# A change to a kernel

A Trainium2 kernel in raw Bass. Each change is traced through the code before it is run; then its result is given, and at the end why.

## The inputs

From the reference program:

~~~python
D_MODEL = 1024
BATCH = 1
SEQ = 512
DEPTH = 1
HEAD_DIM = 64
NA_HEADS = 8
NA_WIDTH = NA_HEADS * HEAD_DIM
NA_ROWS = 8
NA_COLS = 16
GRID_W = 64
DIL_PAIRS = ((128, 1), (512, 4), (2048, 16))
NB_GROUPS = len(DIL_PAIRS)
NB_HEADS_PER_GROUP = 4
NB_HEADS = NB_GROUPS * NB_HEADS_PER_GROUP
NB_WIDTH = NB_HEADS * HEAD_DIM
ALIBI_MAX_EXP = 8.0
LOCAL_QBLOCK = 64
D_FF = 2816
N_IN = 3 * NA_WIDTH + 3 * NB_WIDTH + 2 * D_MODEL
NORM_EPS = 1e-6
ATTN_SCALE = HEAD_DIM ** -0.5
DEPTH_2 = 2
PLE_DIM = 256
ROPE_THETA = 10000.0
EPS = 1e-6
NEG_INF = -1e30
A_HEADS = 8
A_KV_GROUPS = 2
A_CMP_LEN = 32
A_CMP_STRIDE = 16
A_CMP_HIDDEN = 256
A_SEL_LEN = 64
A_TOPK = 16
A_WINDOW = 512
A_Q_CHUNK = 128
A_FORCE_BONUS = 1e4
B_HEADS = 8
B_KV_HEADS = 2
B_WINDOW = 128
B_BLOCK = 128
C_HEADS = 8
C_Q_RANK = 256
C_KV_RANK = 256
C_NOPE = 64
C_ROPE = 32
C_V = 64
C_Q_BLOCK = 128
D_FF_2 = int(math.ceil(8 * D_MODEL / 3 / 256)) * 256
A_Q = A_HEADS * HEAD_DIM
A_KV = A_KV_GROUPS * HEAD_DIM
def setup_inputs(seed=0):
    out = dict(first_inputs(seed))
    for name, value in second_inputs(seed + 1).items():
        if name != "x":
            out[name + "_2"] = value
    return out
def setup_inputs(seed=0):
    import zlib
    import numpy as np
    out = dict(_drawn_inputs(seed))
    spreads = {}
    factors = {'ffn2_post_g': 3.46,
     'mix_norm_2': 4.234,
     'a_cmp_pos_k_2': 8.0,
     'b_sinks_2': 8.0,
     'c_q_norm_2': 8.0,
     'c_kv_norm_2': 8.0,
     'ple_norm_2': 7.033}
    for name, (base, spread) in spreads.items():
        noise = np.random.default_rng([zlib.crc32(name.encode()), seed]).standard_normal(out[name].shape)
        drawn = base * np.exp(spread * noise) if base else spread * noise
        out[name] = jnp.asarray(drawn.astype(out[name].dtype))
    for name, factor in factors.items():
        out[name] = (out[name] * factor).astype(out[name].dtype)
    return out
~~~

## The kernel

This version passes the check below. Parts that the changes do not touch are left out, as marked.

~~~python
from contextlib import ExitStack
import numpy as np
import concourse.bass as bass
from concourse import mybir
F32 = mybir.dt.float32
F32R = mybir.dt.float32r
I32 = mybir.dt.int32
ALU = mybir.AluOpType
ACT = mybir.ActivationFunctionType
AX = mybir.AxisListType.X
T = 512
DM = 1024
KC = 8
FF = 2816
FC = 22
EPS = 1e-6
NEG = -1e30
BIG = 3e38
BASE = 16512
K = 1024
# ... lines 21 to 35 left out
NRAW, NSPL, NMISC, NSWAP = 3, 4, 12, 4
# ... lines 37 to 39 left out
    def then_inc(self, *a):
        return self
    def wait_ge(self, *a):
        return self
    def matmul(self, *a, **k):
        return self
# ... lines 46 to 53 left out
    def tensor_tensor(self, *a, **k):
        return self
    def tensor_scalar(self, *a, **k):
        return self
# ... lines 58 to 76 left out
    def wait_ge(self, *events):
        for ev in events:
            if ev is None or (self.dry and not isinstance(ev, list)):
                continue
            if isinstance(ev, list):
                self.wait_ge(*ev)
                continue
            for sem, v in self.at[ev]:
                if v > self.met.get(sem, 0):
                    self.met[sem] = v
                    self.eng.wait_ge(self.sems[sem], v)
    def then_inc(self, ins, sem, *events):
        self.count[sem] += 1
        for ev in events:
            self.at[ev] = [(sem, self.count[sem])]
        return ins.then_inc(self.sems[sem], 1)
# ... lines 93 to 95 left out
    def __init__(self, bufs, oldest=False):
        self.bufs = bufs
        self.given = [0] * len(bufs) if oldest else None
        self.gives = 0
        self.free = [[] for _ in bufs]
        self.n = 0
        self.out = set()
    def take(self):
        while self.n % len(self.bufs) in self.out:
            assert len(self.out) < len(self.bufs)
            self.n += 1
        if self.given:
            self.n = min((k for k in range(len(self.bufs)) if k not in self.out), key=lambda k: self.given[k])
        i = self.n % len(self.bufs)
        self.n += 1
        self.out.add(i)
        return i, self.bufs[i], self.free[i]
    def give(self, i, *events):
        self.free[i] = list(events)
        self.gives += 1
        if self.given:
            self.given[i] = self.gives
        self.out.remove(i)
class Plan:
# ... lines 120 to 135 left out
        self.split_to = -1
# ... lines 137 to 140 left out
    def step(self, kind, **k):
        k["kind"], k["n"] = kind, len(self.steps)
        self.steps.append(k)
        return k["n"]
# ... lines 145 to 149 left out
    def landing(self, sem):
        self.landed[sem] = self.landed.get(sem, 0) + 16
        ev = ("land", sem, self.landed[sem])
        self.at[ev] = [(sem, self.landed[sem])]
        return ev
# ... lines 155 to 157 left out
        before = ("land", sem, self.landed[sem]) if sem in self.landed else None
# ... lines 159 to 173 left out
        self.xT = t([128, KC, T], 0)
# ... lines 175 to 180 left out
        self.gn = t([128, len(GAINS), KC], o)
        self.gcn = t([128, 8], o + 416)
        self.gh = t([128, 2, KC], o + 448)
        self.ones = t([128, 128], o + 512)
        self.acc = t([128, T], o + 1024)
        self.rstd = t([128, T], o + 3 * K)
        self.st = t([128, 256], o + 5 * K)
        self.tmp = Ring([t([128, T], o + (6 + 2 * i + 2 * (i > 5)) * K) for i in range(7)])
        assert o + 22 * K + BASE <= 229368
        self.Sr = Ring([t([128, T], RA + (78 + 2 * i) * K) for i in range(5)] + [t([128, T], o + 18 * K)])
        banks = [self.nc.alloc_psum_tensor(f"bk{i}", [128, T], F32) for i in range(8)]
        self.PB = Ring(banks[0:4])
        self.OB = Ring(banks[4:8], oldest=True)
        self.half = self.st[:, 240:248]
        self.vt = self.st[:, 232:240]
        self.nv = self.st[:, 248:256]
        self.acc_free = None
        self.acc_tok = None
        self.last_square = None
        self.v_free = None
        self.v_tok = None
        self.rf_tok = None
        self.nv_tok = None
        self.oT_free = None
    def unit(self, name, m, c0, n, ahead=2):
        u = len(self.units)
        self.units.append((name, m, c0, n))
        self.split_to = max(self.split_to, u + ahead)
        return u, self.spl[u % NSPL][:, 0, 0:n], self.spl[u % NSPL][:, 1, 0:n]
    def stream(self, ahead, on=("act", "dve")):
        u = len(self.units) - 1
        self.step("stream", load_to=u + ahead + 2, split_to=u + ahead, on=on)
    def dense(self, parts, xs, M=128, ring=None):
        b, bank, bt = (ring or self.PB).take()
# ... lines 215 to 221 left out
    def abreast(self, names, xs, cut=1):
# ... lines 223 to 249 left out
    def square_in(self, src, first, *t, on="pool"):
        if first:
            n = self.step("square", src=src, q=None, f=self.acc_free, t=list(t))
            return (n, "a"), (n, "a")
        i, q, f = self.tmp.take()
        n = self.step("square", src=src, q=q, f=f, t=list(t), acc_t=self.acc_tok, on=on)
        if on == "sums":
            self.last_square = (i, q, (n, "a"))
            return self.acc_tok, (n, "a")
        self.tmp.give(i, (n, "p"))
        return (n, "p"), (n, "a")
    def rms(self, width, tok, dst, free, n=4, squares=(), summed=None):
        got, held = [], []
        summed = [] if summed is None else summed
        def first():
            b, bank, bt = self.PB.take()
            late, self.last_square = (None if squares else self.last_square), None
            s = self.step("var", bank=bank, bt=bt, tok=tok, cols=n, width=width, v_free=self.v_free,
                          accs=squares or [[self.acc]], late=late and late[1:])
            if late:
                self.tmp.give(late[0], (s, "pe"))
            summed.append((s, "pe"))
            if not squares:
                self.acc_free = (s, "pe")
            held.append((b, bank, (s, "d")))
            self.sums_bank = held[-1]
            self.v_tok = (s, "p")
        def second(nv=0, dst=dst, at=0):
            b, bank, bt = held.pop() if held else self.PB.take()
            s = self.step("rstd", bank=bank, bt=bt, dst=dst, free=free, v=self.v_tok, nv=nv, at=at, behind=None)
            self.v_free = [(s, "pe"), (s, "nv")] if nv else (s, "pe")
            self.PB.give(b, (s, "a"))
            got.append((s, "a"))
            return s, bank
        return first, second, got
# ... lines 285 to 290 left out
        first, second, got = self.rms(DM, self.acc_tok, self.rstd[:], self.vec_now(), n=n)
# ... lines 292 to 319 left out
    def embed(self, l, m0, ps_at, w_at, free, raw_at=None):
        ps = self.tile([128, 2, 2, T], ps_at, F32R)
        ws = self.tile([128, 2, 2, 2, 256], w_at, F32R)
        raw, ready, sums = [], [], {}
# ... lines 324 to 346 left out
            n = self.step("dense", bank=bank[:], bt=bt, parts=[(None, tiles)], load_to=-1, split_to=-1)
# ... lines 348 to 357 left out
    def postnorm(self, gain, ft, xt, gi, product, store, n=4):
        first, second, got = self.rms(DM, self.acc_tok, self.rstd[:], self.vec_now())
        self.stream(4, on=("act",))
# ... lines 361 to 363 left out
        self.stream(4, on=("dve",))
# ... lines 365 to 393 left out
        free = self.now()
# ... lines 395 to 540 left out
    def gates(self, name, ms, H, sooner=()):
# ... lines 542 to 560 left out
            n = self.step("dense", bank=bank[:], bt=bt, parts=[(u, tiles[2 * k:2 * k + 2])], load_to=u + 4, split_to=u + 2,
                          first=k == 0, last=k == 3)
# ... lines 563 to 590 left out
        for half in (0, 1):
# ... lines 592 to 612 left out
    def project(self, name, m, xs, dst, free, view=lambda a: a, M=128):
        return self.evacuate(self.PB, *self.dense([(name, m, 0, list(range(8)))], xs, M), dst, free, view=view, M=M)
    def evacuate(self, ring, b, bank, tok, dst, free, view=lambda a: a, M=128):
# ... lines 616 to 625 left out
    def tokens_first(self, name, ncol, per, xs, dst, free, toks_of=None, nk=8, by=None):
# ... lines 627 to 629 left out
        for k0 in range(0, nk, per):
            u, wh, wl = self.unit(name, 0, k0 * ncol, per * ncol)
            ws = []
            for j in range(per):
                xh, xl, xt = xs(k0 + j)
# ... lines 635 to 643 left out
    def go(self):
        D, tile, RA = self.D, self.tile, self.RA
        tmp, PB, OB, st = self.tmp, self.PB, self.OB, self.st
# ... lines 647 to 650 left out
        xt = [self.landing(f"x{c}") for c in range(KC)]
# ... lines 652 to 654 left out
        self.one_tok, self.half_tok, self.gh_tok = ("one", "half", "gh")
        b, bank, _ = OB.take()
# ... lines 657 to 659 left out
        for c in range(KC):
            ht.append(self.gained(0, c, xt[c]))
            if c in START:
# ... lines 663 to 669 stand in the diff
        post, ft = self.add_post(free)
        fetch, halves, product, store = self.embed(0, 0, 40 * K, 32 * K, free)
        self.down("f1_d", FC, xs, post, early=True, at=((2, fetch), (4, halves)))
        xt, ht = self.postnorm(lambda c: self.gh[:, 0, c:c + 1], ft, xt, 2, product, store)
        H = self.hs(ht)
        fr = self.now()
# ... lines 676 to 708 left out
        for h in range(8):
            for qt in range(4):
# ... lines 711 to 715 left out
                def done(t, es, h=h, qt=qt):
# ... lines 717 to 722 left out
                na_us.append(dict(
                    half=h % 2, most=2, w=256, q=lambda h=h, qt=qt, p0=p0: qa[p0:p0 + 64, h // 2, qt * 128:(qt + 1) * 128],
# ... lines 725 to 727 left out
                    scale=0.125, nm=nm(qt * 8 + h), sm=sm(qt * 8 + h), open=opn, done=done,
# ... lines 729 to 736 left out
        fr = self.now()
# ... lines 738 to 748 left out
        for g in range(3):
# ... lines 750 to 769 left out
            for t, hh in order:
# ... lines 771 to 793 left out
                us.append(dict(
                    half=hh % 2, most=4, w=(b - a) * 128,
# ... lines 796 to 800 left out
                    vt=lambda v_t=v_t: v_t, o=lambda t=t, hh=hh, obk=obk: head_out(obk[t][1], hh),
                    sms=dil_cols(S_SM, t, hh), rss=dil_cols(S_RS, t, hh), ot=lambda t=t, obk=obk: obk[t][2]))
            back = [lambda: there.extend(self.gate_back("ga", m) for m in range(2))]
# ... lines 804 to 808 left out
        def sums(n=n):
# ... lines 810 to 812 left out
        fr = self.now()
# ... lines 814 to 831 left out
        free = self.now()
# ... lines 833 to 835 left out
        xt, ht = self.postnorm(lambda c: self.gn[:, 3, c:c + 1], ft, xt, 4, product, store)
        xs = self.ffn("f2", ht, wide=2)
        free = self.now()
        post, ft = self.add_post(free)
        fetch, halves, product, store = self.embed(1, 0, 40 * K, 32 * K, free)
        self.down("f2_d", FC, xs, post, early=True, at=((2, fetch), (4, halves)))
# ... lines 842 to 866 stand in the diff
        rp = self.st[:, 0:63]
        z = (self.step("zero", dst=rp, t=self.now()), "d")
        z = self.load(rp[:, 16:47], D["rpb"], z)
# ... lines 870 to 872 left out
    def rope_tables(self):
# ... lines 874 to 884 left out
        done = []
# ... lines 886 to 903 left out
    def merge(self, mg, fr, branches, group, hooks=None, view=None, there=()):
        toks = [None] * KC
        back = Ring([self.tile([128, T], self.RA + (80 + 2 * i) * K) for i in range(4)])
        back.free = [[fr] for _ in range(4)]
        order = [(m0, n, m) for m0 in range(0, KC, group) for n in range(len(branches)) for m in range(m0, m0 + group)]
        got = []
        def fetch(j):
            if j < len(order):
                _, n, m = order[j]
# ... lines 913 to 944 left out
    def rope(self, bank, b, tok, parts, cs, sn, tr, free, normed=False, then=None, later=False, done=None, rows=(0, 128)):
# ... lines 946 to 955 left out
        before = ("land", sem, self.landed[sem]) if sem in self.landed else None
        r0, r1 = rows
        pairs = [(slice(r0, r1, 2), slice(r0 + 1, r1, 2)), (slice(r0 + 1, r1, 2), slice(r0, r1, 2))]
        for _ in pairs:
# ... lines 960 to 976 left out
    def layer(self, L, xt, ht):
        D, tile, RA = self.D, self.tile, self.RA
        tmp, PB, OB, st = self.tmp, self.PB, self.OB, self.st
        nm, sm, columns, cn = self.nm, self.sm, self.columns, self.cn
        H = self.hs(ht)
        fr = self.now()
        s_ = str(L)
# ... lines 984 to 1026 left out
        def roped(name, m, dst, fr=fr, then=None):
            b, bank, tok = self.dense([(name, m, 0, list(range(8)))], H)
            res = []
            def fn():
                if not rr_t:
                    turned_tables()
                parts = dst if then is not None else [(dst, 0, 128)]
# ... lines 1034 to 1067 left out
        def heads_in(m, later=False, between=None):
            width = 256 if m % 2 else 384
            u, wh, wl = self.unit("cup" + s_, m, 0, 2 * width)
            res = []
            for n, x in ((1, 1), (0, 0), (0, 2))[:width // 128]:
                b, bank, bt = PB.take()
                tiles = []
                for c in range(2):
# ... lines 1076 to 1082 stand in the diff
            def turning():
                places = to_place[m // 2] = []
                def rotated(d):
                    for f in places:
                        f(d)
                    places[:] = [d]
                b, bank, tok = res[2]
                self.rope(bank, b, tok, [(pe[m // 2], 0, 128)], rt_[:, 2, :], rt_[:, 3, :], r_t[2:4], [fr, idle], later=later,
                          done=rotated)
            got = []
            for R, (b, bank, tok) in ((kf, res[0]), (qf, res[1])):
                took = [R[j].take() for j in range(2)]
                w = []
                if later and R is qf:
                    k = self.step("rows", dst=[took[j][1][64 * j:64 * j + 64, :] for j in range(2)],
                                  src=[bank[64 * j:64 * j + 64, :] for j in range(2)],
                                  t=[tok, took[0][2], took[1][2], fr, idle])
                    w = [(k, "d")] * 2
                for j in range(2 - len(w)):
                    k = self.step("copied", dst=took[j][1][64 * j:64 * j + 64, :], src=bank[64 * j:64 * j + 64, :],
                                  t=[tok, took[j][2], fr, idle])
# ... lines 1104 to 1109 stand in the diff
            qt2 = []
            def place(d):
                rows = ((32, 64), (0, 96))[m % 2]
                k = self.step("rows", dst=[tq[1 - j][1][32 + 32 * j:64 + 32 * j, :] for j in range(2)],
                              src=[pe[m // 2][rows[j]:rows[j] + 32, :] for j in range(2)],
# ... lines 1115 to 1132 left out
        for h, qt in [(hp + 4 * j, qt) for hp in range(4) for qt in (0, 2, 1, 3) for j in range(2)]:
# ... lines 1134 to 1143 left out
            def done(t, es, h=h, qt=qt):
# ... lines 1145 to 1160 left out
        fr = self.now()
# ... lines 1162 to 1173 left out
        for qt in range(4):
            for h in range(8):
# ... lines 1176 to 1180 left out
                def done(tok, es, qt=qt, h=h):
# ... lines 1182 to 1190 left out
                us.append(dict(
                    half=h // 4, most=4 if qt == 0 else 2, w=(qt + 1 - a) * 128,
# ... lines 1193 to 1198 left out
                    vt=lambda: v_t, o=lambda qt=qt, h=h: half_out(obk[qt][1], h), extra=extra,
                    sms=columns(S_SM, qt * 8 + h, 1), rss=columns(S_RS, qt * 8 + h, 1), ot=lambda qt=qt: obk[qt][2]))
        k2 = [tile([128, 2, 2, 560], RA + int(o_ * K), F32R) for o_ in (32, 52)]
        w2 = tile([128, 2, 192], RA + 41 * K)
# ... lines 1203 to 1205 left out
        def keys(kv, fr):
# ... lines 1207 to 1214 left out
                kt2[kv].extend(w_)
                return w_[0] + w_[1]
            if kv == 0:
# ... lines 1218 to 1223 stand in the diff
                tmp.give(i, *put(r_, d))
            for g in range(2):
                for p0, sh in ((0, 0), (64, 1)):
# ... lines 1227 to 1231 left out
        fr = self.now()
# ... lines 1233 to 1238 left out
        def squeeze(kv, half):
# ... lines 1240 to 1242 left out
            for j4 in (2 * half, 2 * half + 1):
                u, wh, wl = self.unit("cw1" + s_, kv, j4 * 1024, 1024)
                ws = []
                for jj in range(4):
                    j = j4 * 4 + jj
                    xh, xl = (k2[kv][:, p, :, :].rearrange("p g t -> p (g t)")[:, 2 * j:2 * j + 1089:16] for p in range(2))
# ... lines 1249 to 1256 left out
            def flip():
                i2, yy, f2 = tmp.take()
                b2, bank2, bt2 = OB.take()
                k = self.step("gelu", t=(c, "a"), bank=bank2, bt=bt2,
                              hb=st[:, 160 + 2 * kv:162 + 2 * kv], x=xx, y=yy, f2=f2,
                              h=hids[kv][:].rearrange("p c g n -> p c (g n)")[:, :, 0:69], free=fr)
                OB.give(b2, (k, "b", 1))
                tmp.give(i, (k, "d"))
                tmp.give(i2, (k, "d"))
                hid_t.append((k, "d"))
# ... lines 1267 to 1284 left out
        b, bank, bt = OB.take()
# ... lines 1286 to 1291 left out
        def crossing(hs, last):
            return self.step("cmp_cross", banks=[g[1] for g in got], bts=[g[2] for g in got], qq=qq, qt_=list(qt_), kcm=kcm,
                             kc_t=kc_t, dst=cross, hs=hs, last=last)
        crossing((2, 3, 0), False)
# ... lines 1296 to 1305 stand in the diff
        sg = tile([128, 4, 24], RA + 45 * K)
        sgs = tile([128, 4, 24], RA + 55 * K)
        n = self.step("gates", sg=sg, sgs=sgs, src=va[:, :, 384:408], t=[fr2, v_t])
# ... lines 1309 to 1314 left out
        for qt in range(4):
            for kind in range(2):
                for h in range(8):
# ... lines 1318 to 1352 left out
                    def later(qt=qt, kind=kind, h=h, f_=cmp_scores):
# ... lines 1354 to 1357 left out
                    def done(tok, es, qt=qt, kind=kind, h=h):
# ... lines 1359 to 1382 left out
        fr = self.now()
# ... lines 1384 to 1400 left out
        post, xt, ht = residual(7 + 3 * L, xt)
# ... lines 1402 to 1404 left out
        post, xt, ht = residual(8 + 3 * L, xt)
        self.down("f3" + s_ + "_d", FC, xs, post)
        self.factor()
        H = self.hs(ht)
        fr = self.now()
        if L == 0:
            fetch, halves, product, store = self.embed(1, 4, RA, RA + 8 * K, fr, raw_at=RA + 16 * K)
        new, back, due, ht = [], {}, [], []
        if L == 1:
            self.goal, self.goal_t = tile([128, KC, T], RA), []
        def squares():
            for f in due:
                f()
            due.clear()
# ... lines 1419 to 1422 left out
        def gate(m, bg, gb, tg):
            i, s, f = tmp.take()
            io, o, to = back[m]
            k = self.step("gated", g=gb, tg=tg, o=o, to=to, s=s, f=f, r=self.rf_tok, sum=None)
            PB.give(bg, (k, "g"))
            tmp.give(io, (k, "o"))
            n = self.step("ple", m=m, s=s, t=[(k, "o"), xt[m]])
# ... lines 1430 to 1436 stand in the diff
                                  scale=self.gn[:, 12, m:m + 1])
                    self.goal_t.append((k, "a"))
# ... lines 1439 to 1446 stand in the diff
            if L == 0 and m == 5:
                halves()
            squares()
            if L == 0 and m == KC - 1:
                for j in range(4):
                    product(j)
                ht = [self.gained(9, c, list(new[c]), tg) for c in range(3)]
            if self.factor_due:
                self.late.append(lambda a=(m, bg, gb, tg): gate(*a))
# ... lines 1456 to 1464 stand in the diff
            xt = [[a, b] for a, b in zip(xt, ht)]
            for j in range(4):
                store(j)
            self.factor()
        return xt, ht
# ... lines 1470 to 1487 left out
    src = bank[0:4, 0:256].rearrange("p (k c) -> p k c", k=2)
# ... lines 1489 to 1491 left out
def tensor(e, P):
    pe = e.eng
    def three(o, wh, wl, xh, xl, start, stop):
        pe.matmul(o, wh, xh, start=start, stop=False)
        pe.matmul(o, wh, xl, start=False, stop=False)
        return pe.matmul(o, wl, xh, start=False, stop=stop)
    for s in P.steps:
        kind, n = s["kind"], s["n"]
        if kind == "here":
            e.here((n, "pe"))
        elif kind == "idle_products":
            e.wait_ge(P.one_tok)
            for _ in range(12):
                pe.matmul(s["bank"], P.ones[:], P.ones[:], start=True, stop=True)
        elif kind == "dense":
            e.wait_ge(s["bt"])
            for i, (u, tiles) in enumerate(s["parts"]):
                if u is not None:
                    e.wait_ge(("hi", u), ("lo", u))
                for j, (wh, wl, xh, xl, xt) in enumerate(tiles):
                    e.wait_ge(xt)
                    end = j == len(tiles) - 1
                    last = end and s.get("last", True)
                    ins = three(s["bank"], wh, wl, xh, xl, i == 0 and j == 0 and s.get("first", True),
# ... lines 1516 to 1521 stand in the diff
                u, *planes = s["us"][k][c // per]
                xh, xl, xt = s["xs"][c]
                e.wait_ge(("hi", u), ("lo", u), xt, s["bts"][k])
                wh, wl = (w[:, c % per * 128:(c % per + 1) * 128] for w in planes)
                ins = three(s["banks"][k][:], wh, wl, xh, xl, c == 0, c == KC - 1)
                if c == KC - 1:
                    e.then_inc(ins, "sums", ("used", u), (n, "pe", k))
                elif c % per == per - 1:
                    e.then_inc(ins, "sums", ("used", u))
        elif kind == "tokens":
            u = s["u"]
            e.wait_ge(("hi", u), ("lo", u))
            for i, w in enumerate(s["ws"]):
                e.wait_ge(w["xt"])
                first, last = w["k"] == 0, w["k"] == s["nk"] - 1
                for t in range(4):
                    e.wait_ge(s["bts"][t])
# ... lines 1539 to 1542 left out
                    if t == 3 and i == len(s["ws"]) - 1:
                        e.then_inc(ins, "sums", ("used", u), (n, "pe", t))
                    elif last:
                        e.then_inc(ins, "sums", (n, "pe", t))
        elif kind == "var":
            e.wait_ge(s["bt"], s["tok"], P.one_tok)
# ... lines 1549 to 1560 left out
            e.then_inc(ins, "stats", (n, "pe"))
        elif kind == "flip":
            e.wait_ge(*s["bts"], P.c_tok)
# ... lines 1564 to 1641 left out
        elif kind == "cmp_v":
# ... lines 1643 to 1646 left out
            e.then_inc(ins, "stats", (n, "pe"))
        elif kind == "cmp_cross":
            e.wait_ge(*s["bts"], s["kc_t"])
# ... lines 1650 to 1672 left out
        elif kind == "cmp_value":
            e.wait_ge(s["bt"], s["t"], s["vc_t"])
# ... lines 1675 to 1679 left out
def scalar(e, P):
    act = e.eng
    def halves(s):
        while e.parted <= min(s["split_to"], len(P.units) - 1):
# ... lines 1684 to 1688 left out
            e.then_inc(act.copy(P.spl[u % NSPL][:, 0, 0:n], P.raw[u % NRAW][:, 0:n]), "halves", ("hi", u))
            e.parted += 1
    for s in P.steps:
# ... lines 1692 to 1698 stand in the diff
                halves(s)
        elif kind == "tokens":
            halves(s)
# ... lines 1702 to 1710 left out
        elif kind == "gain":
            e.wait_ge(s["t"], P.g_tok)
            gi, c = s["gi"], s["c"]
            e.then_inc(act.activation(P.hT[:, 0, c, :], P.xT[:, c, :], ACT.Copy, scale=P.gn[:, gi, c:c + 1]), "acts", (n, "a"))
# ... lines 1715 to 1724 left out
        elif kind == "swiglu":
            for w in s["ws"]:
                e.wait_ge((n, "g", w["j"]), w["fe"])
                e.then_inc(act.activation(w["e"][:], w["s"][:], ACT.Tanh, scale=0.5), "acts", (n, "t", w["j"]))
            for w in s["ws"]:
                e.wait_ge((n, "p", w["j"]), s["free"])
                e.then_inc(act.copy(w["hi"], w["s"][:]), "acts", (n, "a", w["j"]))
        elif kind == "split":
            e.wait_ge(s["t"])
            e.then_inc(act.copy(s["hi"], s["src"]), "acts", (n, "a"))
        elif kind == "score":
            for j, b in enumerate(s["bs"]):
                for i, w in enumerate(b["ws"]):
                    S = b["S"][:, w["at"]:w["at"] + w["w"]]
                    e.wait_ge((n, "m", j, i))
                    e.then_inc(act.activation(S, S, ACT.Exp, bias=w["nm"], scale=-1.0, accum_out=w["sm"]), "exps", (n, "e", j, i))
# ... lines 1741 to 1777 left out
        elif kind == "copied":
            e.wait_ge(s["t"])
            e.then_inc(act.activation(s["dst"], s["src"], ACT.Square if s.get("square") else ACT.Copy, scale=s.get("scale", 1.0)),
                       "acts", (n, "a"))
        elif kind == "leave":
            e.wait_ge(s["v"], s["done"], s["f"])
            e.then_inc(act.activation(s["rows"][:, 0, :], s["banks"][0][:], ACT.Copy, scale=P.vt[:, s["t"]:s["t"] + 1]),
                       "acts", (n, 0))
        elif kind == "gelu":
            e.wait_ge((n, "y"))
            y = s["y"][:, 0:140].rearrange("p (c n) -> p c n", c=2)[:, :, 0:69]
            e.then_inc(act.activation(y, y, ACT.Tanh, scale=0.7978845608028654), "acts", (n, "t"))
        elif kind == "cmp_cross":
            if s["last"]:
                e.wait_ge((n, "pe", 0))
                e.then_inc(act.copy(s["dst"][:, 0, :], s["banks"][0][:]), "acts", (n, "a"))
# ... lines 1794 to 1801 left out
        elif kind == "gates":
            e.wait_ge(s["t"])
            e.then_inc(act.activation(s["sg"][:], s["src"], ACT.Tanh, scale=0.5), "acts", (n, "a"))
# ... lines 1805 to 1808 left out
def vector(e, P):
    dve = e.eng
    def rests(s):
        while e.parted <= min(s["split_to"], len(P.units) - 1):
            u = e.parted
            n = P.units[u][3]
            e.wait_ge(("hi", u))
            hi, lo = (P.spl[u % NSPL][:, p, 0:n] for p in range(2))
            e.then_inc(dve.tensor_tensor(lo, P.raw[u % NRAW][:, 0:n], hi.bitcast(F32), ALU.subtract), "rests", ("lo", u))
            e.parted += 1
    def vec(ins, *events):
        return e.then_inc(ins, "vecs", *events)
    for s in P.steps:
        kind, n = s["kind"], s["n"]
        if kind == "here":
            e.here((n, "dve"))
        elif kind == "begin":
            vec(dve.memset(P.ones[:], 1.0), P.one_tok)
            vec(dve.memset(P.half, -0.5), P.half_tok)
# ... lines 1828 to 1834 stand in the diff
                rests(s)
        elif kind == "square":
            if s["q"] is not None and s["on"] == "dve":
                e.wait_ge((n, "a"), s["acc_t"])
                vec(dve.tensor_tensor(P.acc[:], P.acc[:], s["q"][:], ALU.add), (n, "p"))
        elif kind == "gain":
            gi, c = s["gi"], s["c"]
            e.wait_ge((n, "a"), s["t"], s["low"], P.g_tok)
            vec(dve.scalar_tensor_tensor(P.hT[:, 1, c, :], P.xT[:, c, :], P.gn[:, gi, c:c + 1], P.hT[:, 0, c, :].bitcast(F32),
                                         ALU.mult, ALU.subtract), (n, "d"))
        elif kind == "var":
# ... lines 1846 to 1851 stand in the diff
                vec(dve.tensor_copy(P.nv[:, 0:s["nv"]], P.vt[:, 0:s["nv"]]), (n, "nv"))
        elif kind == "by_rstd":
            e.wait_ge(s["r"], s["t"])
            vec(dve.tensor_tensor(s["dst"], s["src"], s.get("rs", P.rstd[0:s["dst"].shape[0], :]), ALU.mult), (n, "d"))
# ... lines 1856 to 1862 left out
        elif kind == "swiglu":
            for w in s["ws"]:
                e.wait_ge(w["tg"], w["f"], s["r"])
# ... lines 1866 to 1877 left out
                vec(dve.tensor_tensor(w["lo"], w["s"][:], w["hi"].bitcast(F32), ALU.subtract), (n, "d", w["j"]))
        elif kind == "split":
            e.wait_ge((n, "a"), s["t"])
            vec(dve.tensor_tensor(s["lo"], s["src"], s["hi"].bitcast(F32), ALU.subtract), (n, "d"))
        elif kind == "score":
            for j, b in enumerate(s["bs"]):
                e.wait_ge((n, "pe", j), b["f"])
                for i, w in enumerate(b["ws"]):
                    c, k = w["at"], w["w"]
                    e.wait_ge(w["tt"])
                    e.then_inc(dve.tensor_tensor_reduce(b["S"][:, c:c + k], b["bank"][:, c:c + k], w["table"], -w["scale"],
# ... lines 1889 to 1920 left out
        elif kind in ("zero", "ones"):
# ... lines 1922 to 1951 left out
        elif kind == "weigh":
            for r in range(4):
                s4, o4 = (a[:, :, r * 128:(r + 1) * 128] for a in (s["s"], s["o"]))
                e.wait_ge((n, "pe", r), s["f"], s["ot"])
                vec(dve.tensor_tensor(s4, s["banks"][r][:, 0:384].rearrange("p (c l) -> p c l", c=3), o4, ALU.mult), (n, "d", r))
# ... lines 1957 to 1963 stand in the diff
            e.wait_ge(s["tg"], s["r"], s["f"])
            vec(dve.tensor_tensor(s["s"][:], s["g"][:], P.rstd[:], ALU.mult), (n, "g"))
        elif kind == "opened":
            x = s["s"]
            e.wait_ge(s["t"], s["to"], s["f"])
# ... lines 1969 to 1975 left out
                vec(dve.tensor_tensor(s["sum"][:], s["sum"][:], x[:], ALU.add), (n, "d"))
        elif kind == "merged":
            e.wait_ge((n, "a"), s["t"])
            vec(dve.scalar_tensor_tensor(s["lo"], s["s"][:], 0.5, s["hi"].bitcast(F32), ALU.mult, ALU.subtract), (n, "d"))
# ... lines 1980 to 2005 left out
            vec(dve.tensor_scalar(s["dst"][:], y[:], -3.1415925, None, ALU.max), (n, "d"))
# ... lines 2007 to 2043 left out
                vec(dve.tensor_scalar(x[:, ch, :], s["bank"][:, ch * 70:ch * 70 + 69], s["hb"][:, ch:ch + 1], None, ALU.add),
                    (n, "b", ch))
# ... lines 2046 to 2058 left out
                vec(dve.tensor_copy(s["dst"][:, 1, :], s["banks"][1][:]), (n, "d"))
# ... lines 2060 to 2076 left out
            vec(dve.scalar_tensor_tensor(S3, s["bank"][:, 0:256].rearrange("p (h n) -> p h n", h=8), 0.125, mk,
                                         ALU.mult, ALU.add), (n, "b"))
# ... lines 2079 to 2096 left out
            e.wait_ge((n, "pe"), s["f"])
            vec(dve.tensor_copy(s["PT"][:, 0:256], s["bank"][:, 0:256]), (n, "d"))
        elif kind == "plus":
            x = P.xT[:, s["m"], :]
# ... lines 2101 to 2107 stand in the diff
            e.wait_ge(s["v"], s["done"], s["f"])
            vec(dve.tensor_scalar(s["rows"][:, 1, :], s["banks"][1][:], P.vt[:, s["t"]:s["t"] + 1], None, ALU.mult), (n, 1))
def gpsimd(e, P):
    pool = e.eng
    for s in P.steps:
        kind, n = s["kind"], s["n"]
# ... lines 2114 to 2117 left out
            pool.dma_start(s["dst"], s["src"]).then_inc(e.sems[s["sem"]], 16)
        elif kind == "square":
            if s["q"] is not None and s["on"] == "pool":
                e.wait_ge((n, "a"), s["acc_t"])
                e.then_inc(pool.tensor_tensor(P.acc[:], P.acc[:], s["q"][:], ALU.add), "pools", (n, "p"))
        elif kind == "var":
# ... lines 2124 to 2129 stand in the diff
        elif kind == "scale_table":
            e.wait_ge(s["t"], s["r"])
            e.then_inc(pool.tensor_tensor(s["x"], s["x"], P.rstd[:], ALU.mult), "pools", (n, "p"))
        elif kind == "rope":
            e.wait_ge(s["t"])
            e.then_inc(pool.tensor_tensor(s["sw"][:], s["sw"][:], s["sn"], ALU.mult), "pools", (n, "s"))
def sync(e, P):
    sp = e.eng
    def weights(to):
        while e.loaded <= min(to, len(P.units) - 1):
            i = e.loaded
            name, m, c0, n = P.units[i]
            if i >= NRAW:
                e.wait_ge(("hi", i - NRAW), ("lo", i - NRAW))
            sp.dma_start(P.raw[i % NRAW][:, 0:n], P.D[name][m, :, c0:c0 + n]).then_inc(e.sems[f"w{i % NRAW}"], 16)
            e.loaded += 1
    for s in P.steps:
        kind, n = s["kind"], s["n"]
        if kind == "begin":
            sp.dma_start(P.gn[:], P.D["gains"]).then_inc(e.sems["g"], 16)
            for c in range(KC):
                sp.dma_start(P.xT[:, c, :], P.D["xT"][:, c, :]).then_inc(e.sems[f"x{c}"], 16)
# ... lines 2152 to 2158 left out
        elif kind == "swap":
            e.wait_ge(s["t"])
            for to, of in s["pairs"]:
                sp.dma_start(s["sw"][to, :], s["y"][of, :]).then_inc(e.sems[s["sem"]], 16)
        elif kind == "leave":
            for h in range(2):
                e.wait_ge((n, h))
                sp.dma_start(P.out[s["t"], :, h * T:(h + 1) * T], s["rows"][:, h, :]).then_inc(e.sems[f"o{2 * s['t'] + h}"], 16)
        elif kind == "end":
            e.wait_ge([("land", sem, v) for sem, v in P.landed.items() if sem[0] in "omh"])
def build(nc, D, out):
# ... lines 2170 to 2176 left out
    P = Plan(nc, D, out)
    for u in range(len(P.units)):
        P.at["raw", u] = [(f"w{u % NRAW}", 16 * (u // NRAW + 1))]
    with ExitStack() as ctx:
        names = [n for group in SIGNALS.values() for n in group] + LANDINGS
        sems = {n: ctx.enter_context(nc.semaphore("s_" + n)) for n in names}
# ... lines 2183 to 2186 left out
        def _(eng):
# ... lines 2188 to 2200 left out
def _fm(w, cols=None):
# ... lines 2202 to 2261 left out
    I = {k: np.asarray(v) for k, v in inputs.items()}
# ... lines 2263 to 2321 left out
    w2 = []
# ... lines 2323 to 2338 left out
~~~

## The check

Each version is built for the chip and then run in the instruction-level simulator with its race detector on. The run must end, and the outputs must be finite and agree with the reference within bounds. A version can fail by a data race, a semaphore race, a deadlock, NaN or inf, wrong values, a read of memory that it has not written, or a refusal by the build. The simulator fills memory that was never written with NaN and refuses most reads of bytes that still belong to an earlier tile.

## Change 1, to the kernel above

~~~diff
--- before.py
+++ after.py
@@ -663,7 +663,7 @@
                 self.step("stream", load_to=-1, split_to=START[c], on=("act", "dve"))
         def sums():
             for c in range(KC):
-                self.acc_tok, r = self.square_in(self.xT[:, c, :], c == 0, xt[c], on="dve")
+                self.acc_tok, r = self.square_in(self.xT[:, c, :], c == 0, xt[c], on="dve" if c < KC - 1 else "sums")
             self.factor()
         xs = self.ffn("f1", ht, hook=self.rope_tables(), wide=1, cut=2, then=sums)
         free = self.now()
@@ -842,25 +842,34 @@
         xt, ht = self.postnorm(lambda c: self.gh[:, 1, c:c + 1], ft, xt, 6, product, store)
         for L in range(2):
             xt, ht = self.layer(L, xt, ht)
-        first, _, _ = self.rms(DM, self.acc_tok, None, None)
+        last = self.last
+        bank = PB.bufs[last["bank"]]
         lower = [OB.take() for t in range(4)]
         upper = [PB.take() for t in range(3)]
-        bts = [g[2] for g in lower + upper]
-        def flip(bts, todo):
-            n = self.step("flip", bts=bts, todo=[(bank[:, (m % 4) * 128:(m % 4) * 128 + 128],
-                                                  self.goal[:, m, t * 128:(t + 1) * 128], self.goal_t[m]) for m, t, bank in todo])
-            return (n, "pe")
-        flip(bts, [(m, t, lower[t][1]) for m in range(4) for t in range(4)]
-             + [(m, t, upper[t][1]) for m in range(4, 7) for t in range(3)])
-        first()
-        _, bank, bt = self.sums_bank
-        done = [flip([], [(7, t, upper[t][1]) for t in range(3)]), flip([bt], [(m, 3, bank) for m in range(4, 8)])]
+        ups = [upper[0][1], upper[1][1], upper[2][1], bank]
+        def summed(h, b, bt):
+            return self.step("sum_half", h=h, bank=b, bt=bt, tok=last["acc"], q=last["q"], t=last["sq"][h], v_free=self.v_free)
+        def flip(h, bts):
+            out = []
+            for t in (2 * h, 2 * h + 1):
+                n = self.step("flip", bts=bts, todo=[((lower[t][1] if m < 4 else ups[t])[:, (m % 4) * 128:(m % 4) * 128 + 128],
+                                                      self.goal[:, m, t * 128:(t + 1) * 128],
+                                                      self.goal_t[m if m < KC - 1 else m + h]) for m in range(KC)])
+                out.append((n, "pe"))
+            return out
+        v0 = summed(0, ups[2], upper[2][2])
+        done = flip(0, [lower[0][2], lower[1][2], upper[0][2], upper[1][2]])
         rows = tile([128, 4, 2, T], RA + 16 * K)
-        banks = [[lower[t][1], upper[t][1] if t < 3 else bank] for t in range(4)]
-        for t in range(4):
-            self.step("leave", t=t, rows=rows[:, t], banks=banks[t], v=self.v_tok, done=done[t // 3], f=self.goal_free)
-            for h in range(2):
-                self.landing(f"o{2 * t + h}")
+        def leave(t, v):
+            self.step("leave", t=t, rows=rows[:, t], banks=[lower[t][1], ups[t]], v=(v, "p"), done=done[t], f=self.goal_free)
+            for j in range(2):
+                self.landing(f"o{2 * t + j}")
+        leave(0, v0)
+        v1 = summed(1, bank, last["free"])
+        done += flip(1, [lower[2][2], lower[3][2], (v0, "d"), (v1, "d")])
+        leave(1, v0)
+        leave(2, v1)
+        leave(3, v1)
         self.step("end")
     def bias_tables(self):
         D = self.D
@@ -1076,7 +1085,7 @@
                     xh, xl, xt_ = CX(n)(c)
                     a_ = width * c + 128 * x
                     tiles.append((wh[:, a_:a_ + 128], wl[:, a_:a_ + 128], xh, xl, xt_))
-                k = self.step("dense", bank=bank[:], bt=bt, parts=[(u, tiles)], load_to=u + 4, split_to=u + 2)
+                k = self.step("dense", bank=bank[:], bt=bt, parts=[(u, tiles)], load_to=u + 4, split_to=u if later else u + 2)
                 res.append((b, bank, (k, "pe")))
                 if between is not None and n == 1:
                     between()
@@ -1104,6 +1113,8 @@
                     w.append((k, "a"))
                 PB.give(b, *w)
                 got.append((took, w))
+            if later:
+                self.stream(2)
             if m % 2 == 0:
                 turning()
             tq = got[1][0]
@@ -1218,6 +1229,7 @@
                 kt2[kv].append(roped("kc" + s_, 0, lambda r: [(r, 0, 128)], fr=fr, then=put))
             else:
                 b, bank, tok = self.dense([("kc" + s_, 1, 0, list(range(8)))], H)
+                self.stream(3)
                 i, r_, f = tmp.take()
                 d = self.times_rstd(r_[:], bank[:], [tok, f])
                 PB.give(b, d)
@@ -1296,10 +1308,10 @@
         n = crossing((1,), True)
         cross_t = [(n, "a"), (n, "d")]
         for g in range(2):
-            b, bank, bt = OB.take()
+            b, bank, bt = PB.take()
             n = self.step("cmp_v", g=g, bank=bank, bt=bt, hr=hr, w2=w2, t=[d, w2_t], bd=bd, bd_t=bd_t)
             vc_t = (n, "a")
-            OB.give(b, vc_t)
+            PB.give(b, vc_t)
         tmp.give(i3, (n, "pe"))
         for g in range(2):
             OB.give(got[g][0], cross_t[g])
@@ -1430,7 +1442,7 @@
             tmp.give(i, (n, "d"))
             new.append([(n, "d")])
             def square():
-                self.acc_tok, r = self.square_in(self.xT[:, m, :], m == 0, (n, "d"), on="pool" if m < KC - 1 else "sums" if L == 1 else "dve")
+                self.acc_tok, r = self.square_in(self.xT[:, m, :], m == 0, (n, "d"), on="pool" if m < KC - 1 else "dve")
                 new[m].append(r)
                 if L == 1:
                     k = self.step("copied", dst=self.goal[:, m, :], src=self.xT[:, m, :], t=[(n, "d"), fr],
@@ -1439,8 +1451,36 @@
             due.append(square)
         bring(0)
         bring(1)
+        def last_by_halves():
+            m = KC - 1
+            b, bank, bt = PB.take()
+            u, wh, wl = self.unit("plg" + s_, m, 0, K)
+            k = self.step("dense_halves", bank=bank, bt=bt, u=u, load_to=u, split_to=u,
+                          tiles=[(wh[:, c * 128:(c + 1) * 128], wl[:, c * 128:(c + 1) * 128], *H(c)) for c in range(KC)])
+            squares()
+            i, s, f = tmp.take()
+            iq, q, fq = tmp.take()
+            io, o, to = back[m]
+            last = dict(bank=b, q=q, acc=self.acc_tok, free=[], sq=[])
+            for h in range(2):
+                cols = slice(256 * h, 256 * h + 256)
+                g = self.step("gated", g=bank[:, cols], tg=(k, "pe", h), o=o[:, cols], to=to, s=s[:, cols], f=f, r=self.rf_tok,
+                              sum=None, cols=cols)
+                n = self.step("ple", m=m, s=s[:, cols], t=[(g, "o"), xt[m]], cols=cols)
+                w = self.step("square", src=self.xT[:, m, cols], q=q[:, cols], f=fq, t=[(n, "d")], acc_t=None, on="sums")
+                w2 = self.step("copied", dst=self.goal[:, m, cols], src=self.xT[:, m, cols], t=[(n, "d"), fr],
+                               scale=self.gn[:, 12, m:m + 1])
+                last["free"].append((g, "g"))
+                last["sq"].append((w, "a"))
+                self.goal_t.append((w2, "a"))
+            PB.give(b, *last["free"])
+            self.last = last
+            self.goal_free = fr
         for m in range(KC):
             bring(m + 2)
+            if L == 1 and m == KC - 1:
+                last_by_halves()
+                return None, None
             bg, gb, tg = self.dense([("plg" + s_, m, 0, list(range(8)))], H)
             if L == 0 and m == 3:
                 fetch()
@@ -1456,9 +1496,6 @@
             else:
                 gate(m, bg, gb, tg)
         xt = new
-        if L == 1:
-            squares()
-            self.goal_free = fr
         if L == 0:
             ht += [self.gained(9, c, list(xt[c]), tg) for c in range(3, KC)]
             squares()
@@ -1516,6 +1553,22 @@
                                 last and i == len(s["parts"]) - 1)
                     if last:
                         e.then_inc(ins, "sums", ("used", u), (n, "pe"))
+        elif kind == "dense_halves":
+            u = s["u"]
+            e.wait_ge(s["bt"], ("hi", u), ("lo", u))
+            for h in range(2):
+                for j, (wh, wl, xh, xl, xt) in enumerate(s["tiles"]):
+                    e.wait_ge(xt)
+                    ins = three(s["bank"][:, 256 * h:256 * h + 256], wh, wl, xh[:, 256 * h:256 * h + 256], xl[:, 256 * h:256 * h + 256],
+                                j == 0, j == KC - 1)
+                e.then_inc(ins, "sums", (n, "pe", h))
+        elif kind == "sum_half":
+            e.wait_ge(s["bt"], s["tok"], s["t"], P.one_tok)
+            for a in (P.acc, s["q"]):
+                for c in (2 * s["h"], 2 * s["h"] + 1):
+                    ins = pe.matmul(s["bank"][:, c:c + 1], a[:, c * 128:(c + 1) * 128], P.ones[:, 0:1],
+                                    start=a is P.acc and c == 2 * s["h"], stop=a is not P.acc, skip_group_check=True)
+            e.then_inc(ins, "stats", (n, "pe"))
         elif kind == "abreast":
             for c, k in s["order"]:
                 per = KC // len(s["us"][k])
@@ -1692,7 +1745,7 @@
         kind, n = s["kind"], s["n"]
         if kind == "here":
             e.here((n, "act"))
-        elif kind in ("dense", "abreast", "squeeze"):
+        elif kind in ("dense", "dense_halves", "abreast", "squeeze"):
             halves(s)
         elif kind == "stream":
             if "act" in s["on"]:
@@ -1828,7 +1881,7 @@
             e.wait_ge(P.g_tok)
             for i, j in ((0, 1), (1, 5)):
                 vec(dve.tensor_scalar(P.gh[:, i, :], P.gn[:, j, :], 0.5, None, ALU.mult), P.gh_tok)
-        elif kind in ("dense", "abreast", "squeeze", "tokens"):
+        elif kind in ("dense", "dense_halves", "abreast", "squeeze", "tokens"):
             rests(s)
         elif kind == "stream":
             if "dve" in s["on"]:
@@ -1846,6 +1899,10 @@
             k = s["cols"] * len(s["accs"])
             e.wait_ge((n, "pe"), s["v_free"])
             vec(dve.tensor_scalar(P.vt[:, 0:k], s["bank"][:, 0:k], 1.0 / s["width"], EPS, ALU.mult, ALU.add), (n, "d"))
+        elif kind == "sum_half":
+            c = 2 * s["h"]
+            e.wait_ge((n, "pe"), s["v_free"])
+            vec(dve.tensor_scalar(P.vt[:, c:c + 2], s["bank"][:, c:c + 2], 1.0 / DM, EPS, ALU.mult, ALU.add), (n, "d"))
         elif kind == "rstd":
             if s["nv"]:
                 e.wait_ge(s["v"])
@@ -1957,7 +2014,7 @@
         elif kind == "gated":
             x = s["s"]
             e.wait_ge(s["tg"], s["r"], s["f"])
-            vec(dve.tensor_tensor(x[:], s["g"][:], P.rstd[:], ALU.mult), (n, "g"))
+            vec(dve.tensor_tensor(x[:], s["g"][:], P.rstd[:, s.get("cols", slice(0, T))], ALU.mult), (n, "g"))
             e.wait_ge((n, "t"), s["to"])
             vec(dve.scalar_tensor_tensor(x[:], x[:], 1.0, s["o"][:], ALU.add, ALU.mult), (n, "o"))
         elif kind == "sigmoid":
@@ -2101,7 +2158,7 @@
             e.wait_ge(s["t"])
             vec(dve.tensor_tensor(x, x, s["bank"][:], ALU.add), (n, "d"))
         elif kind == "ple":
-            x = P.xT[:, s["m"], :]
+            x = P.xT[:, s["m"], s.get("cols", slice(0, T))]
             e.wait_ge(s["t"])
             vec(dve.scalar_tensor_tensor(x, s["s"][:], 0.5, x, ALU.mult, ALU.add), (n, "d"))
         elif kind == "leave":
@@ -2124,6 +2181,10 @@
             k = s["cols"] * len(s["accs"])
             e.wait_ge((n, "d"), P.half_tok)
             e.then_inc(pool.tensor_tensor(P.vt[:, 0:k], P.vt[:, 0:k], P.half[:, 0:k], ALU.pow), "pools", (n, "p"))
+        elif kind == "sum_half":
+            c = 2 * s["h"]
+            e.wait_ge((n, "d"), P.half_tok)
+            e.then_inc(pool.tensor_tensor(P.vt[:, c:c + 2], P.vt[:, c:c + 2], P.half[:, 0:2], ALU.pow), "pools", (n, "p"))
         elif kind == "both":
             e.wait_ge(s["t"])
             e.then_inc(pool.tensor_tensor(s["dst"], s["dst"], s["src"], ALU.add), "pools", (n, "p"))
~~~

### Trace

1. The hunks, in order.
- `sums()`: the square of chunk 7 goes "sums", so `q` is handed to the next "var" through `last_square`.
- Ending: `sum_half` twice, `flip` per token block, four `leave`; banks `lower` (OB), `upper` (PB), `bank`; `vt` columns 0 to 3; `goal_t`.
- `heads_in`: `split_to=u` when `later`, then `stream(2)`.
- `keys`: an added `stream(3)`.
- `cmp_v`: bank taken from PB in place of OB.
- `square()`: "sums" for L == 1 dropped.
- `last_by_halves`: chunk 7 of layer 1 in two halves of 256 tokens; one PB bank, two `tmp` slots, `back[7]`.
- Trailing `squares()` and `goal_free` for L == 1 removed.
- Engine code for `dense_halves` and `sum_half`; `cols` in "gated" and "ple".

2. First hunk. For c = 7, `square_in` returns `self.acc_tok`, which is chunk 6's add, and keeps slot `i`. `first()` picks it up with `late, self.last_square = ...` and gives the slot back at `(s, "pe")`. Whether `factor()` calls `first()` with no `squares` is in lines left out. By the printed `rms`, the slot is released after TensorE has read it.

3. Weight streaming. `halves(s)` loops `while e.parted <= min(s["split_to"], ...)`, so a lower `split_to` only delays. The dense step needs `("hi", u), ("lo", u)`, and `split_to=u` still covers u. `stream(2)` gives `split_to=u+2, load_to=u+4`, the old values. `stream(3)` splits to u+3. With NSPL = 4 the slots of u to u+3 are distinct, and u+3 reuses the slot of u−1, used by an earlier step. The load to u+5 waits on the split of u+5−3 = u+2, which that step or an earlier one performs. No cycle forms. The overwrite guard in `halves` is left out.

4. Does sync load the unit of `dense_halves`? The previous dense step is on a unit at most 3 earlier if the brings are single units, and the printed dense steps load to u+4. The load lines of `sync` and `dense` are left out. ScalarE and VectorE both gained the kind, so `("hi", u)` and `("lo", u)` get raised. `("used", u)` is never raised, and no unit follows: `layer` returns `None, None` and the ending takes none.

5. `cmp_v` on PB. Each trip takes a bank, waits on `bt` and gives it at `(n, "a")`. PB runs out only if four banks are held, and `got` is given back to OB, so it holds none of them. The ring's free list orders the reuse.

6. `dense_halves` in one bank. h = 0 writes columns 0:256 with `start` at j = 0, then signals `(n, "pe", 0)`. h = 1 writes columns 256:512 with its own `start`. The Trainium skill ("PSUM — Partial Sum Buffer") states that a first matmul clears written-bits over the bank and leaves the data. Group 0 has ended by then, so its sums survive.

7. Who reads that bank while h = 1 runs? The "gated" step of h = 0 has `g=bank[:, cols]`, `tg=(k, "pe", h)`. VectorE runs `e.wait_ge(s["tg"], s["r"], s["f"])` and then reads columns 0:256. TensorE, for h = 1, waits only `e.wait_ge(xt)` before its 24 matmuls into columns 256:512 of the same bank. All 128 partitions are involved on both sides. Is there any wait of h = 1 on `(g, "g")`, or of that read on `(k, "pe", 1)`? The printed tensor branch has none, and `tg` names h = 0 only. The same page states that a TensorE write and a VectorE read on one bank and quadrant collide even at disjoint columns, with an error status and wrong data. The read becomes ready exactly when the second half starts, so the overlap is the likely schedule.

8. The rest of "gated" by halves. `s[:, cols]`, `o[:, cols]` and `P.rstd[:, cols]` are all [128, 256]. h = 1 waits on `(k, "pe", 1)`. The ScalarE side that raises `(n, "t")` is left out. "ple" waits `(g, "o")` and `xt[7]`. "square" and "copied" wait `(n, "d")`, and write disjoint halves of `q` and `goal[:, 7]`.

9. `goal_t` count. `squares()` inside `last_by_halves` runs the squares still due, so entries 0 to 6 exist if gate 6 has been emitted by then; `late` is flushed in lines left out. The halves append 7 and 8. `flip` reads `goal_t[7 + h]`: t = 0, 1 cover tokens 0:256 (entry 7), t = 2, 3 cover 256:512 (entry 8). `last["acc"]` is read after `squares()`, so it is chunk 6's add.

10. Banks in the ending. Suppose `last["bank"]` is index b; `n` then stands at b+1. It is given back, and three takes yield b+1, b+2, b+3 mod 4, if none is held. So `ups` holds four distinct banks, and `bank` is guarded by `last["free"]`, both `(g, "g")` events.

11. `sum_half`, h = 0, in `ups[2]`. Order: acc c = 0 (start), acc c = 1, q c = 0, q c = 1. The start clears the bank's bits. Column 1 finds its bit clear and overwrites, and both q products add. h = 1 does the same in `bank` for columns 2, 3. It waits `last["sq"][h]` for q[:, 0:256] or q[:, 256:512], which match c·128. VectorE reads at `(n, "pe")`. The later flips into `ups[2]` and `bank` wait `(v0, "d")` and `(v1, "d")`, which closes those two banks.

12. `vt`. VectorE writes 0:2 after `v_free`, GpSimd raises them to `P.half` after `(n, "d")`; all three operands are in SBUF. `leave` t = 0, 1 wait `(v0, "p")`, t = 2, 3 wait `(v1, "p")`. v1 writes columns 2:4 while leave 0 reads column 0, which are different bytes.

13. `leave` against TensorE. Leave 0 reads `lower[0]` on ScalarE and `ups[0]` on VectorE after `done[0]`. TensorE is then in `lower[1]`, `ups[1]`, `bank` or later banks. `done` ends with four entries. In step order, leave 0 needs v0, the first flip and `goal_free`, and v1 needs "gated" steps emitted earlier, so no wait points backwards. The second flip of each pair repeats `bts`, which `met` skips.

14. Weighing. The ending's bank reuse closes on `(v0, "d")`, `(v1, "d")` and `last["free"]`. The streaming hunks close on counts, with some guards left out. One place stays open in printed lines: step 7, VectorE reading columns 0:256 of the gate bank while TensorE accumulates columns 256:512 with nothing ordering them. The bytes are disjoint, so the fault rests on the bank rule, and the check counts a bank conflict as a race. It comes before anything in the ending. The forecast is a PSUM bank conflict in `last_by_halves`.

Verdict before the run: it fails with a data race (chance of passing: 36 in 100).

### Result

The version failed with a data race.

~~~text
PsumBankConflict: PSUM bank conflict (core 0): DVE READ(bk3) and the earlier PE WRITE(bk3) both use PSUM bank 3, partitions 0-31, and nothing orders them: the earlier instruction is PE instruction #14036 and engine DVE is only synchronized with PE instructions through #14016.
Prior Instruction I-29922 :  PE Matmult out=[dt.float32@bk3_set+256:[[512, 128], [1, 256]]] in=[dt.float32r@t2_50_set+7424:[[8192, 128], [1, 256]], dt.float32r@t10_58_set+768:[[2048, 128], [1, 128]]] start_tensor_calc=False stop_tensor_calc=False tile_size=(128, 128) tile_position=(0, 0) 
Current Instruction I-13301 : DVE TensorTensor wait:S[s_pools]>=108 out=[dt.float32@t19_67_set:[[512, 128], [1, 256]]] in=[dt.float32@bk3_set:[[512, 128], [1, 256]], dt.float32@t17_65_set:[[512, 128], [1, 256]]] op=AluOpType.mult  update:S[s_vecs]++1
~~~

## Why change 1 failed

Another version passed the same check. Against the failing version (the hunks that bear on the fault; 3 others are left out):

~~~diff
--- before.py
+++ after.py
@@ -1453,27 +1452,27 @@
         bring(1)
         def last_by_halves():
             m = KC - 1
-            b, bank, bt = PB.take()
+            two = [PB.take() for h in range(2)]
             u, wh, wl = self.unit("plg" + s_, m, 0, K)
-            k = self.step("dense_halves", bank=bank, bt=bt, u=u, load_to=u, split_to=u,
+            k = self.step("dense_halves", banks=[g[1] for g in two], bts=[g[2] for g in two], u=u, load_to=u, split_to=u,
                           tiles=[(wh[:, c * 128:(c + 1) * 128], wl[:, c * 128:(c + 1) * 128], *H(c)) for c in range(KC)])
             squares()
             i, s, f = tmp.take()
             iq, q, fq = tmp.take()
             io, o, to = back[m]
-            last = dict(bank=b, q=q, acc=self.acc_tok, free=[], sq=[])
+            last = dict(banks=[g[1] for g in two], q=q, acc=self.acc_tok, free=[], sq=[])
             for h in range(2):
                 cols = slice(256 * h, 256 * h + 256)
-                g = self.step("gated", g=bank[:, cols], tg=(k, "pe", h), o=o[:, cols], to=to, s=s[:, cols], f=f, r=self.rf_tok,
+                g = self.step("gated", g=two[h][1][:, 0:256], tg=(k, "pe", h), o=o[:, cols], to=to, s=s[:, cols], f=f, r=self.rf_tok,
                               sum=None, cols=cols)
                 n = self.step("ple", m=m, s=s[:, cols], t=[(g, "o"), xt[m]], cols=cols)
                 w = self.step("square", src=self.xT[:, m, cols], q=q[:, cols], f=fq, t=[(n, "d")], acc_t=None, on="sums")
                 w2 = self.step("copied", dst=self.goal[:, m, cols], src=self.xT[:, m, cols], t=[(n, "d"), fr],
                                scale=self.gn[:, 12, m:m + 1])
+                PB.give(two[h][0], (g, "g"))
                 last["free"].append((g, "g"))
                 last["sq"].append((w, "a"))
                 self.goal_t.append((w2, "a"))
-            PB.give(b, *last["free"])
             self.last = last
             self.goal_free = fr
         for m in range(KC):
@@ -1555,11 +1554,12 @@
                         e.then_inc(ins, "sums", ("used", u), (n, "pe"))
         elif kind == "dense_halves":
             u = s["u"]
-            e.wait_ge(s["bt"], ("hi", u), ("lo", u))
+            e.wait_ge(("hi", u), ("lo", u))
             for h in range(2):
+                e.wait_ge(s["bts"][h])
                 for j, (wh, wl, xh, xl, xt) in enumerate(s["tiles"]):
                     e.wait_ge(xt)
-                    ins = three(s["bank"][:, 256 * h:256 * h + 256], wh, wl, xh[:, 256 * h:256 * h + 256], xl[:, 256 * h:256 * h + 256],
+                    ins = three(s["banks"][h][:, 0:256], wh, wl, xh[:, 256 * h:256 * h + 256], xl[:, 256 * h:256 * h + 256],
                                 j == 0, j == KC - 1)
                 e.then_inc(ins, "sums", (n, "pe", h))
         elif kind == "sum_half":
~~~

`last_by_halves` takes one bank, `b, bank, bt = PB.take()`, and `dense_halves` writes both halves into it through `s["bank"][:, 256 * h:256 * h + 256]`. The first "gated" step reads `bank[:, cols]` after `tg=(k, "pe", h)` with h = 0, while TensorE goes on to the 24 matmuls of h = 1 without waiting for that read.

The message fits by arithmetic. I-13301 reads bk3 columns 0:256 and is synchronized through #14016, likely the end of half 0. I-29922 writes `bk3_set+256`. Its offsets 768 = 6·128 and 7424 = 4096 + 6·512 + 256 give chunk 6, the `wh, xl` product, which is matmul 6·3 + 2 = 20 of half 1; 14016 + 20 = 14036.

The rule comes from the Trainium skill, "PSUM — Partial Sum Buffer": two engines must be kept apart per bank and quadrant, not per address. The message applies the same rule.

The repair takes `two = [PB.take() for h in range(2)]`, writes `s["banks"][h][:, 0:256]` after `s["bts"][h]`, and reads `two[h][1][:, 0:256]`. Each read now waits for every write to its bank, which cures the fault.

A chip would be harmed whenever the accesses overlap (not run): that page reports a collision error and mostly wrong reads even at disjoint columns.

The trace in hindsight. Two sentences are too strong. Step 7's "The read becomes ready exactly when the second half starts" leaves out the printed waits on `s["r"]` and `s["f"]`; in the message the read carries a wait on `s_pools` and meets matmul 20 of half 1. Step 4's "the printed dense steps load to u+4" overlooks the one in `embed`, which has `load_to=-1` and no unit. Step 7 decided it: it found the VectorE read of columns 0:256 gated only on `(k, "pe", 0)` against 8·3 = 24 matmuls into columns 256:512, the pair in the message, and cited the bank rule. Step 14's claim that the check counts a bank conflict as a race is not in the printed text of the check; the message bears it out. Steps 2, 3, 4, 8 and 9 rested on left-out lines; step 4's "at most 3 earlier" and step 10's "if none is held" were assumptions. The printed repair keeps the `goal_t.append` line of the halves; three of its hunks are left out, so it does not show whether the streaming and `cmp_v` lines were kept, and those doubts stay open here.

To carry over. When a matmul output is split into column halves so that VectorE or ScalarE can start on the first half early, check whether both halves lie in one PSUM bank and quadrant. If they do, something has to order the read and TensorE's writes of the other half (the reader waits for the last TensorE write to that bank, or TensorE waits for the read before it writes the other half), or the halves have to be kept apart, for example each in its own bank.
